# A change to a kernel

A Trainium2 kernel in Tile. Each change is traced through the code before it is run; then its result is given, and at the end why.

## The inputs

From the reference program:

~~~python
D_MODEL = 1024
BATCH = 1
SEQ = 512
DEPTH = 2
HEAD_DIM = 64
N_BRANCH = 4
BRANCH_WIDTH = D_MODEL // N_BRANCH
POOL_WINDOWS = (2, 4, 8, 16)
N_POOL_GROUPS = len(POOL_WINDOWS)
POOL_GROUP = BRANCH_WIDTH // N_POOL_GROUPS
CONV_K = 3
MOBA_HEADS = BRANCH_WIDTH // HEAD_DIM
MOBA_BLOCK = 256
MOBA_TOPK = 3
MOBA_Q_CHUNK = 64
FOX_HEADS = BRANCH_WIDTH // HEAD_DIM
FOX_Q_BLOCK = 128
D_FF = 4 * D_MODEL
ROPE_THETA = 500000.0
ROPE_DIM = HEAD_DIM // 4
ALPHA = (2 * DEPTH) ** 0.25
BETA = (8 * DEPTH) ** -0.25
LN_EPS = 1e-5
FORGET_BIAS_INIT = 2.0
IN_SPLIT_WIDTHS = (BRANCH_WIDTH,) * 10 + (FOX_HEADS, N_BRANCH * D_MODEL)
IN_WIDTH = 10 * BRANCH_WIDTH + FOX_HEADS + N_BRANCH * D_MODEL
FORGET_COL0 = 10 * BRANCH_WIDTH
kernel_name = "hybrid_parallel_pool_conv_moba_fox_block"
_drawn_inputs = setup_inputs
def setup_inputs(seed: int = 0) -> dict:
    key = jax.random.key(seed)
    ks = jax.random.split(key, 24)
    f32 = jnp.float32
    nrm = lambda k, shape, s: jax.random.normal(k, shape, f32) * s
    x = jax.random.normal(ks[0], (BATCH, SEQ, D_MODEL), f32)
    c = jax.random.normal(ks[1], (BATCH, D_MODEL), f32)
    offsets = jax.random.randint(ks[2], (BATCH, 1), 0, 1024, dtype=jnp.int32)
    positions = jnp.arange(SEQ, dtype=jnp.int32)[None, :] + offsets
    w_ada = nrm(ks[3], (DEPTH, D_MODEL, 6 * D_MODEL), D_MODEL ** -0.5)
    b_ada = nrm(ks[4], (DEPTH, 6 * D_MODEL), 0.01)
    w_in = nrm(ks[5], (DEPTH, D_MODEL, IN_WIDTH), D_MODEL ** -0.5)
    b_in_raw = nrm(ks[6], (DEPTH, IN_WIDTH), 0.01)
    forget_b = FORGET_BIAS_INIT + nrm(ks[7], (DEPTH, FOX_HEADS), 0.1)
    b_in = jnp.concatenate([b_in_raw[:, :FORGET_COL0], forget_b,
                            b_in_raw[:, FORGET_COL0 + FOX_HEADS:]], axis=-1)
    w_pool = nrm(ks[8], (DEPTH, N_POOL_GROUPS, POOL_GROUP, POOL_GROUP), POOL_GROUP ** -0.5)
    pool_scale = 1.0 + nrm(ks[9], (DEPTH, BRANCH_WIDTH), 0.02)
    conv_w = nrm(ks[10], (DEPTH, CONV_K, BRANCH_WIDTH), CONV_K ** -0.5)
    w_branch = nrm(ks[11], (DEPTH, N_BRANCH, BRANCH_WIDTH, D_MODEL), BRANCH_WIDTH ** -0.5)
    w_o = nrm(ks[12], (DEPTH, D_MODEL, D_MODEL), BETA * D_MODEL ** -0.5)
    ln1_g = 1.0 + nrm(ks[13], (DEPTH, D_MODEL), 0.02)
    ln1_b = nrm(ks[14], (DEPTH, D_MODEL), 0.02)
    w_up = nrm(ks[15], (DEPTH, D_MODEL, D_FF), D_MODEL ** -0.5)
    b_up = nrm(ks[16], (DEPTH, D_FF), 0.01)
    w_down = nrm(ks[17], (DEPTH, D_FF, D_MODEL), BETA * D_FF ** -0.5)
    ln2_g = 1.0 + nrm(ks[18], (DEPTH, D_MODEL), 0.02)
    ln2_b = nrm(ks[19], (DEPTH, D_MODEL), 0.02)
    return {"x": x, "c": c, "positions": positions, "w_ada": w_ada, "b_ada": b_ada,
            "w_in": w_in, "b_in": b_in, "w_pool": w_pool, "pool_scale": pool_scale,
            "conv_w": conv_w, "w_branch": w_branch, "w_o": w_o, "ln1_g": ln1_g, "ln1_b": ln1_b,
            "w_up": w_up, "b_up": b_up, "w_down": w_down, "ln2_g": ln2_g, "ln2_b": ln2_b}
def setup_inputs(seed=0):
    import zlib
    import numpy as np
    out = dict(_drawn_inputs(seed))
    spreads = {}
    factors = {'b_ada': 3.251, 'pool_scale': 22.263, 'b_up': 8.0}
    for name, (base, spread) in spreads.items():
        noise = np.random.default_rng([zlib.crc32(name.encode()), seed]).standard_normal(out[name].shape)
        drawn = base * np.exp(spread * noise) if base else spread * noise
        out[name] = __import__('jax').numpy.asarray(drawn.astype(out[name].dtype))
    for name, factor in factors.items():
        out[name] = (out[name] * factor).astype(out[name].dtype)
    return out
~~~

## The kernel

This version passes the check below. Lines that stand in the diff are not repeated here, as marked.

~~~python
from contextlib import ExitStack
import concourse.bass as bass
import concourse.tile as tile
from concourse import mybir
from concourse._compat import with_exitstack
F32 = mybir.dt.float32
F32R = mybir.dt.float32r
BF16 = mybir.dt.bfloat16
I32 = mybir.dt.int32
AF = mybir.ActivationFunctionType
ALU = mybir.AluOpType
AX = mybir.AxisListType
PSUM = bass.MemoryType.PSUM
P = 128
D = 1024
T = 512
NT = T // P
KD = D // P
DEPTH = 2
FF = 4096
ALPHA = (2 * DEPTH) ** 0.25
# ... lines 22 to 32 stand in the diff
    nc = tc.nc
    V, S, G, TE = nc.vector, nc.scalar, nc.gpsimd, nc.tensor
    cp = ctx.enter_context(tc.tile_pool(name="cp", bufs=1))
    up = ctx.enter_context(tc.tile_pool(name="up", bufs=UNITS))
    wp = ctx.enter_context(tc.tile_pool(name="wp", bufs=1))
    tp = ctx.enter_context(tc.tile_pool(name="tp", bufs=T2_BUFS))
    sp = ctx.enter_context(tc.tile_pool(name="sp", bufs=6))
    pp = ctx.enter_context(tc.tile_pool(name="pp", bufs=1, space=PSUM))
    cnt = [0]
    def nm(s):
        cnt[0] += 1
        return f"{s}_{cnt[0]}"
    def unit(shape=(P, 1024), dt=F32):
        return up.tile(list(shape), dt, tag="unit", name=nm("unit"))
    def t2(n=512, dt=F32):
        return tp.tile([P, n], dt, tag="t2", name=nm("t2"))
    def small(n=1, tag="s1"):
        return sp.tile([P, n], F32, tag=tag, name=nm("s"))
    PB = {"mm": 3, "br": 1, "S": 2, "tr": 2}
    def bank(tag):
        return pp.tile([P, 512], F32, tag=tag, name=nm("ps_" + tag), bufs=PB[tag])
    def rd(ap):
        return ap.bitcast(F32)
    def split(hi, lo, src):
        S.copy(hi, src)
        V.tensor_tensor(lo, src, rd(hi), op=ALU.subtract)
    def mm3(ps, wh, wl, ah, al, first, last):
        TE.matmul(ps, wh, ah, start=first, stop=False)
        TE.matmul(ps, wh, al, start=False, stop=False)
        TE.matmul(ps, wl, ah, start=False, stop=last)
    cst = cp.tile([P, NCONST], F32, name="cst")
    nc.sync.dma_start(cst, consts)
    ident = cst[:, C_IDENT:C_IDENT + P]
    identb = cp.tile([P, P], BF16, name="identb")
    maskb = cp.tile([P, P], BF16, name="maskb")
    tri = cp.tile([P, P], F32R, name="tri")
    rot = cp.tile([P, P], F32R, name="rot")
    ones = cp.tile([P, P], F32R, name="ones")
    onef = cp.tile([P, P], F32, name="onef")
    V.tensor_copy(identb, ident)
    V.tensor_copy(maskb, cst[:, C_MASK:C_MASK + P])
    V.tensor_copy(tri, cst[:, C_TRI:C_TRI + P])
    V.tensor_copy(rot, cst[:, C_ROT:C_ROT + P])
    G.memset(onef, 1.0)
    V.tensor_copy(ones, onef)
    mhalf = cp.tile([P, 1], F32, name="mhalf")
    G.memset(mhalf, -0.5)
    B_IN, B_GATE, B_UP, B_CONV, B_PS, B_C = 0, 18, 50, 82, 88, 90
    cols, hgate, qbias = [], [], []
    for l in range(DEPTH):
        st = unit()[:, 0:P]
        G.memset(st, 0.0)
        def rows(dst, src, n):
            nc.sync.dma_start(st[dst:dst + n, :], src.rearrange("(r p) -> r p", p=P))
        rows(B_IN, b_in[l, 0:2304], 18)
        rows(B_GATE, b_in[l, 2564:6660], 32)
        rows(B_UP, b_up[l], 32)
        nc.sync.dma_start(st[B_CONV:B_CONV + 6, :], conv_w[l].rearrange("k (t p) -> (k t) p", p=P))
        rows(B_PS, pool_scale[l], 2)
        rows(B_C, c[0], 8)
        ps = bank("tr")
        TE.transpose(ps[:, :P], st, ident)
        cl = cp.tile([P, P], F32, name=f"cols{l}")
        V.tensor_copy(cl, ps[:, :P])
        cols.append(cl)
        hg = cp.tile([P, 32], F32, name=f"hgate{l}")
        V.tensor_scalar(hg, cl[:, B_GATE:B_GATE + 32], 0.5, None, op0=ALU.mult)
        hgate.append(hg)
        qb = cp.tile([P, 18], F32, name=f"qb{l}")
        V.tensor_scalar(qb, cl[:, 0:18], 0.125, None, op0=ALU.mult)
        qbias.append(qb)
    scol = cp.tile([P, KD], F32, name="scol")
    cc0 = cols[0][:, B_C:B_C + KD]
# ... lines 106 to 113 stand in the diff
    V.tensor_copy(ang, posi)
    V.tensor_scalar(ang, ang, cst[:, C_INV:C_INV + 1], None, op0=ALU.mult)
    MAGIC = 12582912.0
    V.tensor_scalar(kk, ang, 0.15915494309189535, MAGIC, op0=ALU.mult, op1=ALU.add)
    V.tensor_scalar(kk, kk, MAGIC, None, op0=ALU.subtract)
    for part in (6.28125, 0.0019350051879882812, 3.0199159819812327e-07):
        V.scalar_tensor_tensor(ang, kk, -part, ang, op0=ALU.mult, op1=ALU.add)
    V.tensor_scalar(ang, ang, 3.1415925, -3.1415925, op0=ALU.min, op1=ALU.max)
    S.activation(SIN, ang, AF.Sin)
# ... lines 123 to 160 stand in the diff
        for _ in range(n):
            while pending:
                try:
                    next(pending[0])
                    break
                except StopIteration:
                    pending.pop(0)
# ... lines 168 to 216 stand in the diff
    def whl(shape):
        return wp.tile([P] + list(shape), F32R, tag="whl", name=nm("whl"), bufs=WHL_BUFS)
    def kcols(w, c0, n):
        return w[:, c0:c0 + n].rearrange("(k p) m -> p k m", p=P)
    def col_weights(w, c0, n=256):
        raw = load_raw((KD, n), [(lambda r: r, kcols(w, c0, n))])
        for j in range(n // P):
            t = whl((2, KD, P))
# ... lines 225 to 237 stand in the diff
                    heads.append((idx, ps, t))
                    if len(heads) == nh:
                        for i2, p2, tt in heads:
                            for k in range(KD):
# ... lines 242 to 254 stand in the diff
    def token_values(l, c0, n):
        w = w_in[l]
        vb = sp.tile([P, 260], F32, tag="vb", name=nm("vb"), bufs=2)
        nc.sync.dma_start(vb[:, :n], b_in[l:l + 1, c0:c0 + n].broadcast_to([P, n]))
        raw = load_raw((KD, n), [(lambda r: r, kcols(w, c0, n))])
        th, tl = whl((KD, n)), whl((KD, n))
        split(th, tl, raw)
        vh, vl = unit((P, NT, 256), F32R), unit((P, NT, 256), F32R)
        z = None
        if n > 256:
            z = small(16, "z")
        for i in range(NT):
            ps = bank("mm")
            cs = slice(i * P, (i + 1) * P)
            for k in range(KD):
                mm3(ps[:, :n], uT[:, k, 0, cs], uT[:, k, 1, cs], th[:, k], tl[:, k], k == 0, k == KD - 1)
            vt = t2()
            V.tensor_tensor(vt[:, :n], ps[:, :n], vb[:, :n], op=ALU.add)
            split(vh[:, i], vl[:, i], vt[:, 0:256])
            if z is not None:
                V.tensor_copy(z[:, 4 * i:4 * i + 4], vt[:, 256:260])
        return vh, vl, z
    def attention(qs, ks, vh, vl, bias):
        ys = []
        for pr in range(2):
            y = unit((P, 2, T), F32R)
            ys.append(y)
            for hh in range(2):
                h = 2 * pr + hh
                hp = slice(64 * hh, 64 * hh + 64)
                vs = slice(P * pr, P * pr + P)
                pta = unit((P, 2, 2, 256), F32R)
                ptb = [unit((P, 4, 256), F32R) for _ in range(2)]
                pts = [[pta[:, a], ptb[a]] for a in range(2)]
                for a in range(2):
                    G.memset(rd(pts[a][0][:, 1, 0:P]), 0.0)
                    G.memset(rd(pts[a][1][:, 3, 0:P]), 0.0)
                for i in range(NT):
                    nv = P * (i + 1)
                    n = max(256, nv)
                    qc = slice(i * P, (i + 1) * P)
                    sps = bank("S")
                    TE.matmul(sps[:, :n], qs[pr][hp, 0, qc], ks[pr][hp, 0, :n], start=True, stop=False)
                    TE.matmul(sps[:, qc], identb, maskb, start=False, stop=False)
                    if bias is not None:
                        hb = slice(32 * h, 32 * h + 32)
                        TE.matmul(sps[:, :n], bias[0][hb, qc], bias[1][hb, :n], start=False, stop=False,
                                  tile_position=(32 * h, 0))
                    TE.matmul(sps[:, :n], qs[pr][hp, 0, qc], ks[pr][hp, 1, :n], start=False, stop=False)
                    TE.matmul(sps[:, :n], qs[pr][hp, 1, qc], ks[pr][hp, 0, :n], start=False, stop=True)
                    mx, sm = small(), small()
                    V.reduce_max(mx, sps[:, :nv], axis=AX.X, negate=True)
                    pr_ = t2()
                    S.activation(pr_[:, :nv], sps[:, :nv], AF.Exp, bias=mx, accum_out=sm)
                    V.reciprocal(sm, sm)
                    V.tensor_scalar(pr_[:, :nv], pr_[:, :nv], sm, None, op0=ALU.mult)
                    tps = bank("tr")
                    for j in range(i + 1):
                        TE.transpose(tps[:, j * P:(j + 1) * P], pr_[:, j * P:(j + 1) * P], ident)
                    oc = slice((i % 2) * P, (i % 2) * P + P)
                    src = tps[:, :nv].rearrange("p (j q) -> p j q", q=P)
                    split(pts[0][i // 2][:, 0:i + 1, oc], pts[1][i // 2][:, 0:i + 1, oc], src)
                av = bank("mm")
                for half in range(2):
                    nj = 2 * half + 2
                    oc = slice(256 * half, 256 * half + 256)
                    for j in range(nj):
                        mm3(av[:, oc], vh[:, j, vs], vl[:, j, vs], pts[0][half][:, j], pts[1][half][:, j],
                            j == 0, j == nj - 1)
                split(y[hp, 0], y[hp, 1], av[hp, :])
        return ys
    def forget_rows(z):
        mn, e, s, s2, acc = (small(16, "lf") for _ in range(5))
        V.tensor_scalar(mn, z, 0.0, None, op0=ALU.min)
        S.activation(e, z, AF.Abs)
        S.activation(e, e, AF.Exp, scale=-1.0)
        V.tensor_scalar(s, e, 2.0, None, op0=ALU.add)
        V.reciprocal(s, s)
        V.tensor_tensor(s, s, e, op=ALU.mult)
        V.tensor_tensor(s2, s, s, op=ALU.mult)
        V.tensor_scalar(acc, s2, 1.0 / 15, None, op0=ALU.mult)
        for q in (13, 11, 9, 7, 5, 3):
            V.scalar_tensor_tensor(acc, acc, 1.0 / q, s2, op0=ALU.add, op1=ALU.mult)
        V.scalar_tensor_tensor(acc, acc, 1.0, s, op0=ALU.add, op1=ALU.mult)
        V.scalar_tensor_tensor(acc, acc, -2.0, mn, op0=ALU.mult, op1=ALU.add)
        lh = sp.tile([P, 16], F32R, tag="lh", name=nm("lh"), bufs=2)
        ll = sp.tile([P, 16], F32R, tag="lh", name=nm("ll"), bufs=2)
        V.tensor_copy(lh, acc)
        V.tensor_tensor(ll, acc, rd(lh), op=ALU.subtract)
        ps = bank("br")
        for i in range(NT):
            for j in range(i + 1):
                for a, lx in enumerate((lh, ll)):
                    TE.matmul(ps[:, 4 * i:4 * i + 4], tri if j == i else ones, lx[:, 4 * j:4 * j + 4],
                              start=(j == 0 and a == 0), stop=(j == i and a == 1))
        cum = small(16, "lf")
        V.tensor_copy(cum, ps[:, 0:16])
        ch = sp.tile([P, 16], F32R, tag="lh", name=nm("ch"), bufs=2)
        V.tensor_copy(ch, cum)
        c4 = cum.rearrange("p (i h) -> p i h", h=4)
        h4 = rd(ch).rearrange("p (i h) -> p i h", h=4)
        stg = unit((P, 2, NT, 4, 32))
        stq, stk = stg[:, 0], stg[:, 1]
        G.memset(stg, 0.0)
        G.memset(stq[:, :, :, 2:4], 1.0)
        G.memset(stk[:, :, :, 0:2], 1.0)
        V.tensor_copy(stq[:, :, :, 0], h4)
        V.tensor_tensor(stq[:, :, :, 1], c4, h4, op=ALU.subtract)
        V.tensor_scalar(stk[:, :, :, 2], stq[:, :, :, 0], -1.0, None, op0=ALU.mult)
        V.tensor_scalar(stk[:, :, :, 3], stq[:, :, :, 1], -1.0, None, op0=ALU.mult)
        res = unit((P, 2, T), F32R)
        for a in range(2):
            ps = bank("tr")
            for i in range(NT):
                TE.transpose(ps[:, i * P:(i + 1) * P], stg[:, a, i].rearrange("p h c -> p (h c)"), ident)
            S.copy(res[:, a], ps)
        return res[:, 0], res[:, 1]
    def out_project(w, nk, n_outer, act, finish):
        accs = []
        for tags in (("tr", "tr"), ("S", "S"), ("mm", "mm"), ("mm", "br")):
            accs.append([bank(t) for t in tags])
        def block(k, i, ah, al, wh, wl):
            cs = slice(i * P, (i + 1) * P)
            for h in range(2):
                ns = slice(h * 512, h * 512 + 512)
                mm3(accs[i][h], ah[:, cs], al[:, cs], wh[:, ns], wl[:, ns], k == 0, k == nk - 1)
        held = []
        raw = None
        for k in range(nk):
            if k % 2 == 0:
                raw = load_raw((2, 1024), [(lambda r: r, w[k * P:(k + 2) * P, :].rearrange("(a p) m -> p a m", p=P))])
            if k < n_outer:
                t = whl((2, 1024))
                wh, wl = t[:, 0], t[:, 1]
            else:
                wh, wl = unit(dt=F32R), unit(dt=F32R)
            split(wh, wl, raw[:, k % 2])
            ah, al = act(k)
            if k < n_outer:
                for i in range(NT):
                    block(k, i, ah, al, wh, wl)
            else:
                held.append((k, ah, al, wh, wl))
        for i in range(NT):
            for k, ah, al, wh, wl in held:
                block(k, i, ah, al, wh, wl)
            finish(i, accs[i])
    def bcast(row):
# ... lines 403 to 420 stand in the diff
        qk = [None] * 4
        def rotary_evac(idx, ps):
            scale = 0.125 if idx < 2 else 1.0
            b = (qbias[l] if idx < 2 else cl)[:, 8 + idx:9 + idx]
            qf = t2()
            S.activation(qf, ps, AF.Identity, bias=b, scale=scale)
            tmp = unit((P, 2, T), F32R)
            split(tmp[:, 0], tmp[:, 1], qf)
            rp = bank("S")
            TE.matmul(rp, rot, tmp[:, 0], start=True, stop=False)
            TE.matmul(rp, rot, tmp[:, 1], start=False, stop=True)
            a = t2()
            V.tensor_tensor(a, rp, SIN, op=ALU.mult)
            V.tensor_tensor(qf, qf, COS, op=ALU.mult)
            V.tensor_tensor(qf, qf, a, op=ALU.add)
# ... lines 436 to 442 stand in the diff
        def pool_evac(idx, ps):
            pe = t2(528)
            G.memset(pe[:, 0:16], 0.0)
            pv = pe[:, 16:528]
            S.activation(pv, ps, AF.Identity, bias=cl[:, idx:idx + 1])
            cur, w = pe, 1
            sums = {}
            for lvl in range(4 if idx else 2):
                nxt = t2(528)
                if lvl < 3:
                    G.memset(nxt[:, 0:16], 0.0)
                V.tensor_tensor(nxt[:, 16:528], cur[:, 16:528], cur[:, 16 - w:528 - w], op=ALU.add)
                cur, w = nxt, 2 * w
                sums[w] = nxt
            pooled = t2()
            for g in range(2):
                hp = slice(64 * g, 64 * g + 64)
                s = sums[(2, 4, 8, 16)[2 * idx + g]]
                V.scalar_tensor_tensor(pooled[hp, :], s[hp, 16:528], cst[hp, C_IW + idx:C_IW + idx + 1],
                                       pe[hp, 16:528], op0=ALU.mult, op1=ALU.subtract)
                V.tensor_tensor(pooled[hp, 0:16], s[hp, 16:32],
                                cst[hp, C_ICNT + 16 * idx:C_ICNT + 16 * idx + 16], op=ALU.mult)
                V.tensor_tensor(pooled[hp, 0:16], pooled[hp, 0:16], pe[hp, 16:32], op=ALU.subtract)
            ph = unit((P, 2, T), F32R)
            split(ph[:, 0], ph[:, 1], pooled)
            wr = t2()[:, 0:P]
            G.memset(wr, 0.0)
            for g in range(2):
                hp = slice(64 * g, 64 * g + 64)
                nc.sync.dma_start(wr[hp, hp], w_pool[l, 2 * idx + g])
            wh = t2(2 * P, F32R).rearrange("p (a m) -> p a m", a=2)
            split(wh[:, 0], wh[:, 1], wr)
            yp = bank("S")
            mm3(yp, wh[:, 0], wh[:, 1], ph[:, 0], ph[:, 1], True, True)
            y = unit((P, 2, T), F32R)
            sc = cl[:, B_PS + idx:B_PS + idx + 1]
            S.activation(y[:, 0], yp, AF.Identity, scale=sc)
            V.scalar_tensor_tensor(y[:, 1], yp, sc, rd(y[:, 0]), op0=ALU.mult, op1=ALU.subtract)
            y_pool[idx] = y
        project(w_in[l], [0], pool_evac, 0)
        y_conv = [None, None]
        cc, zz = [None, None], [None, None]
        def conv_evac(idx, ps):
            kind, t = idx // 2, idx % 2
            if kind == 0:
                cc[t] = t2()
                S.activation(cc[t], ps, AF.Identity, bias=cl[:, 4 + t:5 + t])
            elif kind == 1:
                v = t2(528)
                G.memset(v[:, 14:16], 0.0)
                V.scalar_tensor_tensor(v[:, 16:528], ps, cl[:, 6 + t:7 + t], cc[t], op0=ALU.add, op1=ALU.mult)
                z = t2()
                wc = [cl[:, B_CONV + 2 * j + t:B_CONV + 2 * j + t + 1] for j in range(3)]
                V.tensor_scalar(z, v[:, 16:528], wc[2], None, op0=ALU.mult)
                V.scalar_tensor_tensor(z, v[:, 15:527], wc[1], z, op0=ALU.mult, op1=ALU.add)
                V.scalar_tensor_tensor(z, v[:, 14:526], wc[0], z, op0=ALU.mult, op1=ALU.add)
                zz[t] = z
            else:
                yf = t2()
                V.scalar_tensor_tensor(yf, ps, cl[:, 2 + t:3 + t], zz[t], op0=ALU.add, op1=ALU.mult)
                y = unit((P, 2, T), F32R)
                split(y[:, 0], y[:, 1], yf)
                y_conv[t] = y
        project(w_in[l], [512, 768, 256], conv_evac, 0)
        merged = [unit((P, 2, T)) for _ in range(4)]
# ... lines 508 to 520 stand in the diff
                    tg = t2()
# ... lines 522 to 528 stand in the diff
                    else:
                        V.scalar_tensor_tensor(tg, tg, 1.0, bp, op0=ALU.add, op1=ALU.mult)
                        V.tensor_tensor(m, m, tg, op=ALU.add)
                    if n == 3:
                        hl = unit((P, 2, T), F32R)
# ... lines 534 to 540 stand in the diff
            q = unit((P, 2, T), F32R)
            if idx < 2:
                qf = t2()
                S.activation(qf, ps, AF.Identity, bias=qbias[l][:, 14 + idx:15 + idx], scale=0.125)
                split(q[:, 0], q[:, 1], qf)
            else:
                evac_split(q, ps, cl[:, 14 + idx:15 + idx])
            fqk[idx] = q
        vh, vl, z = token_values(l, 2304, 260)
        cqk = forget_rows(z)
        project(w_in[l], [1792, 2048], fox_evac, 0)
        y_fox = attention(fqk[0:2], fqk[2:4], vh, vl, cqk)
        gates(1, y_conv)
        gates(2, y_moba)
        gates(3, y_fox)
        ada_flush()
        gb, bb = bcast(ln1_g[l:l + 1, :]), bcast(ln1_b[l:l + 1, :])
        pending += [ada_chunk(l, 5)] + ([ada_chunk(l + 1, 0), ada_chunk(l + 1, 1)] if l + 1 < DEPTH else [])
        xn_ = [None] * NT
# ... lines 560 to 573 stand in the diff
        gb2, bb2 = bcast(ln2_g[l:l + 1, :]), bcast(ln2_b[l:l + 1, :])
        def h_hl(k):
# ... lines 576 to 590 stand in the diff
def _constants():
    import numpy as np
    p = np.arange(P)
    cst = np.zeros((P, NCONST), np.float32)
    cst[:, C_MASK:C_MASK + P] = np.where(p[None, :] > p[:, None], -1e38, 0.0)
    cst[:, C_TRI:C_TRI + P] = p[:, None] <= p[None, :]
    d = p % 64
    for m in range(P):
        if d[m] < 8:
            cst[m + 8, C_ROT + m] = -1.0
        elif d[m] < 16:
            cst[m - 8, C_ROT + m] = 1.0
    cst[:, C_IDENT:C_IDENT + P] = np.eye(P)
    t = np.arange(16)
    for idx in range(2):
        for g in range(2):
            w = (2, 4, 8, 16)[2 * idx + g]
            rows = slice(64 * g, 64 * g + 64)
            cst[rows, C_ICNT + 16 * idx:C_ICNT + 16 * idx + 16] = 1.0 / np.minimum(t + 1, w)
            cst[rows, C_IW + idx] = 1.0 / w
    inv = (500000.0 ** (-np.arange(0, 16, 2) / 16.0)).astype(np.float32)
    cst[:, C_INV] = np.where(d < 16, inv[d % 8], 0.0)
    return cst
def kernel(**inputs):
    import numpy as np
    import concourse.bacc as bacc
    from concourse.bass_utils import run_bass_kernel_spmd
    nc = bacc.Bacc("TRN2", target_bir_lowering=False, num_devices=1)
    arrays, args = {}, []
    for name in _INS:
        a = np.ascontiguousarray(inputs[name])
        arrays[f"in_{name}_dram"] = a
        args.append(nc.dram_tensor(f"in_{name}_dram", a.shape, mybir.dt.from_np(a.dtype), kind="ExternalInput").ap())
    cst = _constants()
    arrays["in_consts_dram"] = cst
    args.append(nc.dram_tensor("in_consts_dram", cst.shape, F32, kind="ExternalInput").ap())
    args.append(nc.dram_tensor("out_0_dram", (1, T, D), F32, kind="ExternalOutput").ap())
    with tile.TileContext(nc) as tc:
        decoder_kernel(tc, *args)
    r = run_bass_kernel_spmd(nc, [arrays], core_ids=[0])
    return r.results[0]["out_0_dram"]
~~~

## The check

Each version is built for the chip and then run in the instruction-level simulator with its race detector on. The run must end, and the outputs must be finite and agree with the reference within bounds. A version can fail by a data race, a semaphore race, a deadlock, NaN or inf, wrong values, a read of memory that it has not written, or a refusal by the build. The simulator fills memory that was never written with NaN and refuses most reads of bytes that still belong to an earlier tile. Tile gives a tile its slot at its first write; tiles of one tag take their slots in the order in which the code first writes them, while other ready work may be reordered; a deadlock over slots is found when the kernel is built.

## Change 1, to the kernel above

~~~diff
--- before.py
+++ after.py
@@ -22,11 +22,15 @@
 EPS = 1e-5
 C_MASK, C_TRI, C_ROT, C_IDENT, C_ICNT, C_IW, C_INV = 0, 128, 256, 384, 512, 544, 546
 NCONST = 547
-UNITS = 24
+UNITS = 23
 RAW_BUFS = 2
-WHL_BUFS = 3
-T2_BUFS = 7
-NH = 3
+WHL_BUFS = 4
+WHB_BUFS = 3
+AW_BUFS = 2
+T2_BUFS = 5
+NH = 4
+O_OUTER = 3
+D_OUTER = 27
 @with_exitstack
 def decoder_kernel(ctx, tc, x, c, positions, w_ada, b_ada, w_in, b_in, w_pool, pool_scale, conv_w,
                    w_branch, w_o, ln1_g, ln1_b, w_up, b_up, w_down, ln2_g, ln2_b, consts, out):
@@ -106,8 +110,8 @@
     S.activation(scol, cc0, AF.Tanh, scale=0.5)
     V.tensor_scalar(scol, scol, 1.0, 0.5, op0=ALU.add, op1=ALU.mult)
     V.tensor_tensor(scol, scol, cc0, op=ALU.mult)
-    COS = cp.tile([P, T], F32, name="COS")
-    SIN = cp.tile([P, T], F32, name="SIN")
+    cossin = unit((P, 2, T))
+    COS, SIN = cossin[:, 0], cossin[:, 1]
     posi = t2(dt=I32)
     nc.sync.dma_start(posi, positions.broadcast_to([P, T]))
     ang, kk = t2(), t2()
@@ -123,38 +127,47 @@
     S.activation(kk, ang, AF.Sin, scale=0.5)
     V.tensor_tensor(kk, kk, kk, op=ALU.mult)
     V.tensor_scalar(COS, kk, -2.0, 1.0, op0=ALU.mult, op1=ALU.add)
+    dp = ctx.enter_context(tc.tile_pool(name="dp", bufs=1, space=bass.MemoryType.DRAM))
+    xmid = dp.tile([T, D], F32, name="xmid")
+    csd = dp.tile([P, 2, T], F32, name="csd")
+    nc.sync.dma_start(csd, cossin)
     uT = wp.tile([P, KD, 2, T], F32R, name="uT")
     adac = [[None] * 6 for _ in range(DEPTH)]
     gate_row = [[None] * 6 for _ in range(DEPTH)]
+    def ada_cols(dst, ch, hl, n, ps, c0):
+        for t in range(n):
+            for a in range(2):
+                TE.matmul(ps[:, c0 + 2 * t:c0 + 2 * t + 2], hl[:, a, t * P:(t + 1) * P], ones[:, 0:2],
+                          start=(a == 0), stop=(a == 1))
+        V.tensor_scalar(dst, ps[:, c0:c0 + 2 * n], 1.0 if ch in (1, 4) else 0.0, None, op0=ALU.add)
     def ada_chunk(l, ch):
         acc = unit()
         G.memset(acc, 0.0)
         nc.sync.dma_start(acc[0:1, :], b_ada[l:l + 1, ch * D:(ch + 1) * D])
-        for k in range(0, KD, 2):
-            aw = load_raw((2, 1024), [(lambda r: r, w_ada[l, k * P:(k + 2) * P, ch * D:(ch + 1) * D]
-                                       .rearrange("(a p) m -> p a m", p=P))])
-            for a in range(2):
-                V.scalar_tensor_tensor(acc, aw[:, a], scol[:, k + a:k + a + 1], acc, op0=ALU.mult, op1=ALU.add)
-            yield
-        hl = wp.tile([P, 2, 1024], F32R, tag="whl", name=nm("ahl"), bufs=WHL_BUFS)
-        split(hl[:, 0], hl[:, 1], acc)
+        for h in range(2):
+            for k in range(KD):
+                aw = wp.tile([P, 512], F32, tag="aw", name=nm("aw"), bufs=AW_BUFS)
+                c0 = ch * D + h * 512
+                nc.sync.dma_start(aw, w_ada[l, k * P:(k + 1) * P, c0:c0 + 512])
+                a = acc[:, h * 512:h * 512 + 512]
+                V.scalar_tensor_tensor(a, aw, scol[:, k:k + 1], a, op0=ALU.mult, op1=ALU.add)
+                yield
+        hl = [unit((P, 2, 512), F32R) for _ in range(2)]
+        for h in range(2):
+            split(hl[h][:, 0], hl[h][:, 1], acc[:, h * 512:h * 512 + 512])
         if ch in (2, 5):
             row = unit()
             for h in range(2):
                 ps = bank("br")
-                cs = slice(h * 512, h * 512 + 512)
-                TE.matmul(ps, ones, hl[:, 0, cs], start=True, stop=False)
-                TE.matmul(ps, ones, hl[:, 1, cs], start=False, stop=True)
-                S.copy(row[:, cs], ps)
+                TE.matmul(ps, ones, hl[h][:, 0], start=True, stop=False)
+                TE.matmul(ps, ones, hl[h][:, 1], start=False, stop=True)
+                S.copy(row[:, h * 512:h * 512 + 512], ps)
             gate_row[l][ch] = row
         else:
             ps = bank("br")
-            for t in range(KD):
-                for a in range(2):
-                    TE.matmul(ps[:, 2 * t:2 * t + 2], hl[:, a, t * P:(t + 1) * P], ones[:, 0:2],
-                              start=(a == 0), stop=(a == 1))
             col = cp.tile([P, 2 * KD], F32, name=f"ada{l}_{ch}")
-            V.tensor_scalar(col, ps[:, 0:2 * KD], 1.0 if ch in (1, 4) else 0.0, None, op0=ALU.add)
+            for h in range(2):
+                ada_cols(col[:, KD * h:KD * h + KD], ch, hl[h], 4, ps, 8 * h)
             adac[l][ch] = col
     pending = []
     def ada_step(n=1):
@@ -168,49 +181,51 @@
     def ada_flush():
         while pending:
             ada_step()
-    def stats(r):
-        st = small(12, "bn")
-        V.bn_stats(st[:, 0:6], r[:, 0:512])
-        V.bn_stats(st[:, 6:12], r[:, 512:1024])
+    def finish_stats(st):
         mv = small(2, "mv")
         V.bn_aggr(mv, st.rearrange("p (a b) -> p a b", a=2))
         rstd = small()
         V.tensor_scalar(rstd, mv[:, 1:2], EPS, None, op0=ALU.add)
         G.tensor_tensor(rstd, rstd, mhalf, op=ALU.pow)
         return mv[:, 0:1], rstd
-    def modulate(l, sc, sh, xt, i):
-        mean, rstd = stats(xt)
+    HALF = [slice(0, 512), slice(512, 1024)]
+    def norm_tail(xt, grow, gb, bb, ps, last=False):
+        st = small(12, "bn")
+        for h in range(2):
+            cs = HALF[h]
+            V.tensor_tensor(ps[h], ps[h], grow[:, cs], op=ALU.mult)
+            V.scalar_tensor_tensor(xt[:, cs], xt[:, cs], ALPHA, ps[h], op0=ALU.mult, op1=ALU.add)
+            V.bn_stats(st[:, 6 * h:6 * h + 6], xt[:, cs])
+        mean, rstd = finish_stats(st)
+        st = small(12, "bn")
+        for h in range(2):
+            cs = HALF[h]
+            V.scalar_tensor_tensor(xt[:, cs], xt[:, cs], mean, gb[:, cs], op0=ALU.subtract, op1=ALU.mult)
+            V.scalar_tensor_tensor(xt[:, cs], xt[:, cs], rstd, bb[:, cs], op0=ALU.mult, op1=ALU.add)
+            if not last:
+                V.bn_stats(st[:, 6 * h:6 * h + 6], xt[:, cs])
+        return st
+    def modulate(l, sc, sh, xt, st, i):
+        mean, rstd = finish_stats(st)
         xn = unit()
-        V.tensor_scalar(xn, xt, mean, rstd, op0=ALU.subtract, op1=ALU.mult)
-        v = unit((P, KD, P))
         for h in range(2):
+            V.tensor_scalar(xn[:, HALF[h]], xt[:, HALF[h]], mean, rstd, op0=ALU.subtract, op1=ALU.mult)
             ps = bank("tr")
             for j in range(4):
                 k = 4 * h + j
                 TE.transpose(ps[:, j * P:(j + 1) * P], xn[:, k * P:(k + 1) * P], ident)
             for j in range(4):
                 k = 4 * h + j
-                S.activation(v[:, k, :], ps[:, j * P:(j + 1) * P], AF.Identity,
-                             bias=adac[l][sh][:, 2 * k:2 * k + 1], scale=adac[l][sc][:, 2 * k:2 * k + 1])
-        hi = uT[:, :, 0, i * P:(i + 1) * P]
-        V.tensor_copy(hi, v)
-        V.tensor_tensor(uT[:, :, 1, i * P:(i + 1) * P], v, rd(hi), op=ALU.subtract)
-    def residual_norm(xt, grow, gb, bb, ps):
-        t = unit()
-        for h in range(2):
-            cs = slice(h * 512, h * 512 + 512)
-            V.tensor_tensor(t[:, cs], ps[h], grow[:, cs], op=ALU.mult)
-        r = xt
-        V.scalar_tensor_tensor(r, xt, ALPHA, t, op0=ALU.mult, op1=ALU.add)
-        mean, rstd = stats(r)
-        V.scalar_tensor_tensor(r, r, mean, gb, op0=ALU.subtract, op1=ALU.mult)
-        V.scalar_tensor_tensor(r, r, rstd, bb, op0=ALU.mult, op1=ALU.add)
-        return r
-    def load_raw(shape, parts):
-        n = 1
-        for s in shape:
-            n *= s
-        raw = wp.tile([P] + list(shape), F32, tag="raw", name=nm("raw"), bufs=RAW_BUFS)
+                src, dst = ps[:, j * P:(j + 1) * P], xn[:, k * P:(k + 1) * P]
+                b, a = adac[l][sh][:, 2 * k:2 * k + 1], adac[l][sc][:, 2 * k:2 * k + 1]
+                if j % 2 == 0:
+                    S.activation(dst, src, AF.Identity, bias=b, scale=a)
+                else:
+                    V.tensor_scalar(dst, src, a, b, op0=ALU.mult, op1=ALU.add)
+            v = xn[:, HALF[h]].rearrange("p (k t) -> p k t", t=P)
+            split(uT[:, 4 * h:4 * h + 4, 0, i * P:(i + 1) * P], uT[:, 4 * h:4 * h + 4, 1, i * P:(i + 1) * P], v)
+    def load_raw(shape, parts, tag="raw"):
+        raw = wp.tile([P] + list(shape), F32, tag=tag, name=nm(tag), bufs=RAW_BUFS)
         for dst, src in parts:
             nc.sync.dma_start(dst(raw), src)
         return raw
@@ -225,13 +240,12 @@
             split(t[:, 0], t[:, 1], raw[:, :, j * P:(j + 1) * P])
             yield t
     def project(w, tiles, evac, nh):
-        work = []
+        heads = []
         for ci, c0 in enumerate(tiles):
             for j, t in enumerate(col_weights(w, c0)):
-                work.append(None)
                 idx = 2 * ci + j
-                ps = bank("mm")
                 if idx < nh:
+                    ps = bank("mm" if idx < PB["mm"] else "br")
                     for k in range(KD):
                         mm3(ps[:, 0:256], t[:, 0, k], t[:, 1, k], uT[:, k, 0, 0:256], uT[:, k, 1, 0:256],
                             k == 0, k == KD - 1)
@@ -242,13 +256,13 @@
                                 mm3(p2[:, 256:512], tt[:, 0, k], tt[:, 1, k], uT[:, k, 0, 256:512],
                                     uT[:, k, 1, 256:512], k == 0, k == KD - 1)
                             evac(i2, p2)
-                        heads.clear()
                 else:
+                    ps = bank("mm")
                     for k in range(KD):
                         mm3(ps, t[:, 0, k], t[:, 1, k], uT[:, k, 0], uT[:, k, 1], k == 0, k == KD - 1)
                     evac(idx, ps)
-                ada_step()
-    heads = []
+                ada_step(ada_rate[0])
+    ada_rate = [2]
     def evac_split(dst, ps, bias):
         S.activation(dst[:, 0], ps, AF.Identity, bias=bias)
         V.scalar_tensor_tensor(dst[:, 1], ps, bias, rd(dst[:, 0]), op0=ALU.add, op1=ALU.subtract)
@@ -403,18 +417,52 @@
         b = unit()
         nc.sync.dma_start(b, row.broadcast_to([P, 1024]))
         return b
-    dp = ctx.enter_context(tc.tile_pool(name="dp", bufs=1, space=bass.MemoryType.DRAM))
-    xmid = dp.tile([T, D], F32, name="xmid")
     xsrc = x[0]
     xs = []
     for i in range(NT):
         xt = unit()
         nc.sync.dma_start(xt, x[0, i * P:(i + 1) * P, :])
         xs.append(xt)
-    pending += [ada_chunk(0, 0), ada_chunk(0, 1)]
-    ada_flush()
-    for i in range(NT):
-        modulate(0, 1, 0, xs[i], i)
+    for xt in xs:
+        st = small(12, "bn")
+        for h in range(2):
+            V.bn_stats(st[:, 6 * h:6 * h + 6], xt[:, HALF[h]])
+        mean, rstd = finish_stats(st)
+        V.tensor_scalar(xt, xt, mean, rstd, op0=ALU.subtract, op1=ALU.mult)
+    def first_projection(w, tiles, evac):
+        n = 2 * len(tiles)
+        banks = [bank(t) for t in ("mm", "mm", "mm", "br", "S", "S")[:n]]
+        col = cp.tile([P, KD, 2, 2], F32, name="ada_first")
+        for k in range(KD):
+            acc = t2()[:, 0:256]
+            G.memset(acc, 0.0)
+            aw = load_raw((KD, 256), [(lambda r, q=q: r[:, :, q * P:(q + 1) * P], kcols(w_ada[0], q * D + k * P, P))
+                                      for q in range(2)])
+            for q in range(2):
+                nc.sync.dma_start(acc[0:1, q * P:(q + 1) * P], b_ada[0:1, q * D + k * P:q * D + k * P + P])
+            wt = whl((2, n // 2, 256))
+            raw = load_raw((n // 2, 256), [(lambda r, a=a: r[:, a], w[k * P:(k + 1) * P, c0:c0 + 256])
+                                           for a, c0 in enumerate(tiles)], "raw")
+            for kk in range(KD):
+                V.scalar_tensor_tensor(acc, aw[:, kk], scol[:, kk:kk + 1], acc, op0=ALU.mult, op1=ALU.add)
+            hl = t2(512, F32R).rearrange("p (a m) -> p a m", a=2)
+            split(hl[:, 0], hl[:, 1], acc)
+            ps = bank("tr")
+            for q in range(2):
+                ada_cols(col[:, k, q], q, hl[:, :, q * P:(q + 1) * P], 1, ps, 2 * q)
+            ps = bank("tr")
+            for i in range(NT):
+                TE.transpose(ps[:, i * P:(i + 1) * P], xs[i][:, k * P:(k + 1) * P], ident)
+            v = t2()
+            S.activation(v, ps, AF.Identity, bias=col[:, k, 0, 0:1], scale=col[:, k, 1, 0:1])
+            split(uT[:, k, 0], uT[:, k, 1], v)
+            split(wt[:, 0], wt[:, 1], raw)
+            for m in range(n):
+                ms = slice((m % 2) * P, (m % 2) * P + P)
+                mm3(banks[m], wt[:, 0, m // 2, ms], wt[:, 1, m // 2, ms], uT[:, k, 0], uT[:, k, 1],
+                    k == 0, k == KD - 1)
+        for m in range(n):
+            evac(m, banks[m])
     for l in range(DEPTH):
         pending += [ada_chunk(l, ch) for ch in (2, 3, 4)]
         cl = cols[l]
@@ -436,7 +484,13 @@
             q = unit((P, 2, T), F32R)
             split(q[:, 0], q[:, 1], qf)
             qk[idx] = q
-        project(w_in[l], [1024, 1280], rotary_evac, NH)
+        cossin = unit((P, 2, T))
+        COS, SIN = cossin[:, 0], cossin[:, 1]
+        nc.sync.dma_start(cossin, csd)
+        if l == 0:
+            first_projection(w_in[l], [1024, 1280], rotary_evac)
+        else:
+            project(w_in[l], [1024, 1280], rotary_evac, NH)
         vh, vl, _ = token_values(l, 1536, 256)
         y_moba = attention(qk[0:2], qk[2:4], vh, vl, None)
         y_pool = [None, None]
@@ -508,13 +562,15 @@
         mhl = [None] * KD
         def gates(n, ys):
             for dp in range(4):
-                raw = load_raw((KD + 2, 256), [
-                    (lambda r: r[:, 0:KD], kcols(w_in[l], 2564 + n * D + dp * 256, 256)),
-                    (lambda r: r[:, KD:], w_branch[l, n, :, dp * 256:dp * 256 + 256].rearrange("(k p) m -> p k m", p=P))])
+                raw = load_raw((KD, 256), [(lambda r: r, kcols(w_in[l], 2564 + n * D + dp * 256, 256))])
+                rawb = load_raw((2, 256), [(lambda r: r, w_branch[l, n, :, dp * 256:dp * 256 + 256]
+                                            .rearrange("(k p) m -> p k m", p=P))], "rawb")
                 for j in range(2):
                     d = 2 * dp + j
-                    t = whl((2, KD + 2, P))
+                    t = whl((2, KD, P))
                     split(t[:, 0], t[:, 1], raw[:, :, j * P:(j + 1) * P])
+                    tb = wp.tile([P, 2, 2, P], F32R, tag="whb", name=nm("whb"), bufs=WHB_BUFS)
+                    split(tb[:, 0], tb[:, 1], rawb[:, :, j * P:(j + 1) * P])
                     ps = bank("mm")
                     for k in range(KD):
                         mm3(ps, t[:, 0, k], t[:, 1, k], uT[:, k, 0], uT[:, k, 1], k == 0, k == KD - 1)
@@ -522,7 +578,7 @@
                     S.activation(tg, ps, AF.Tanh, bias=hgate[l][:, n * KD + d:n * KD + d + 1], scale=0.5)
                     bp = bank("br")
                     for k in range(2):
-                        mm3(bp, t[:, 0, KD + k], t[:, 1, KD + k], ys[k][:, 0], ys[k][:, 1], k == 0, k == 1)
+                        mm3(bp, tb[:, 0, k], tb[:, 1, k], ys[k][:, 0], ys[k][:, 1], k == 0, k == 1)
                     m = merged[dp][:, j]
                     if n == 0:
                         V.scalar_tensor_tensor(m, tg, 1.0, bp, op0=ALU.add, op1=ALU.mult)
@@ -534,7 +590,7 @@
                         S.activation(hl[:, 0], m, AF.Identity, scale=0.5)
                         V.scalar_tensor_tensor(hl[:, 1], m, 0.5, rd(hl[:, 0]), op0=ALU.mult, op1=ALU.subtract)
                         mhl[d] = hl
-                    ada_step()
+                    ada_step(ada_rate[0])
         gates(0, y_pool)
         fqk = [None] * 4
         def fox_evac(idx, ps):
@@ -560,14 +616,15 @@
         def finish1(i, ps):
             xt = unit()
             nc.sync.dma_start(xt, xsrc[i * P:(i + 1) * P, :])
-            xn_[i] = residual_norm(xt, gate_row[l][2], gb, bb, ps)
-            modulate(l, 4, 3, xn_[i], i)
-        out_project(w_o[l], KD, 5, lambda k: (mhl[k][:, 0], mhl[k][:, 1]), finish1)
+            xn_[i] = xt
+            st = norm_tail(xt, gate_row[l][2], gb, bb, ps)
+            modulate(l, 4, 3, xt, st, i)
+        out_project(w_o[l], KD, O_OUTER, lambda k: (mhl[k][:, 0], mhl[k][:, 1]), finish1)
         xs = xn_
         hts = [unit((P, 2, T)) for _ in range(FF // P // 2)]
         def up_evac(idx, ps):
             r = t2()
-            V.tensor_scalar(r, ps, cl[:, B_UP + idx:B_UP + idx + 1], 0.0, op0=ALU.add, op1=ALU.max)
+            S.activation(r, ps, AF.Relu, bias=cl[:, B_UP + idx:B_UP + idx + 1])
             S.activation(hts[idx // 2][:, idx % 2], r, AF.Square)
         project(w_up[l], list(range(0, FF, 256)), up_evac, NH)
         ada_flush()
@@ -576,15 +633,13 @@
             t = unit((P, 2, T), F32R)
             split(t[:, 0], t[:, 1], hts[k // 2][:, k % 2])
             return t[:, 0], t[:, 1]
-        xm_ = [None] * NT
         def finish2(i, ps):
-            xm_[i] = residual_norm(xs[i], gate_row[l][5], gb2, bb2, ps)
-            if l + 1 < DEPTH:
-                nc.sync.dma_start(xmid[i * P:(i + 1) * P, :], xm_[i])
-                modulate(l + 1, 1, 0, xm_[i], i)
-            else:
-                nc.sync.dma_start(out[0, i * P:(i + 1) * P, :], xm_[i])
-        out_project(w_down[l], FF // P, 27, h_hl, finish2)
+            last = l + 1 == DEPTH
+            st = norm_tail(xs[i], gate_row[l][5], gb2, bb2, ps, last)
+            nc.sync.dma_start((out[0] if last else xmid)[i * P:(i + 1) * P, :], xs[i])
+            if not last:
+                modulate(l + 1, 1, 0, xs[i], st, i)
+        out_project(w_down[l], FF // P, D_OUTER, h_hl, finish2)
         xsrc = xmid
 _INS = ["x", "c", "positions", "w_ada", "b_ada", "w_in", "b_in", "w_pool", "pool_scale", "conv_w",
         "w_branch", "w_o", "ln1_g", "ln1_b", "w_up", "b_up", "w_down", "ln2_g", "ln2_b"]
~~~

### Trace

1. The hunks in order.
- Constants: UNITS 24 to 23, WHL_BUFS 4, new WHB_BUFS and AW_BUFS, T2_BUFS 5, NH 4, O_OUTER 3, D_OUTER 27.
- COS and SIN move from `cp` into a "unit" tile, which is saved to DRAM `csd`.
- `ada_cols` is new. `ada_chunk` uses tag "aw", 16 yields, and two "unit" tiles for `hl` instead of one "whl" tile.
- `finish_stats`, `norm_tail` and `modulate` are rewritten, with PSUM written in place and `xn` reused. `load_raw` gets a tag.
- `project`: a local `heads`, with head banks mm, mm, mm, br, and two ada steps per tile.
- `first_projection` replaces the first modulate and the first projection of layer 0.
- In the loop, `cossin` is reloaded from `csd`.
- `gates` gets the tags "rawb" and "whb".
- `finish1`, `up_evac` and `finish2` are rewritten, and both `out_project` calls take named outer counts.

2. Space per partition, after the change.
- "unit" 23*4096 = 94208, raw 2*8192 = 16384, whl 4*8192 = 32768, whb 6144, rawb 4096, aw 4096, uT 32768, t2 5*2112 = 10560.
- `cp` is about 6816 and `sp` about 3776. The sum is about 211616.
- The Trainium skill's SBUF page gives about 208 KiB usable, 212992 bytes. By the same sums the old version takes about 211744, so the new total is slightly smaller. Space closes.

3. `first_projection`, k = 0.
- `aw` is (8, 256), with q = 0 in columns 0:128 and q = 1 in 128:256. `acc` row 0 takes both bias pieces after the memset.
- `ada_cols` sums over partitions through `ones`: q = 0 writes ps[:, 0:2], q = 1 writes 2:4. Each two-matmul group finishes before the next `start`, so clearing the bank's bits costs nothing.
- q = 1 gets +1.0 and serves as `scale`, q = 0 as `bias`.
- `banks` are mm, mm, mm, br, with m // 2 and `ms` matching idx = 2*ci + j. k = 7 stops the group, and then the evacuations run. The values agree.

4. Does `modulate` overwrite its source too early? `dst` is xn[:, k*P:(k+1)*P], which the transpose of k reads. The four transposes of a half precede its writes, and Tile orders write after read. ScalarE and VectorE read one bank of `ps`; Tile serializes two engines on one bank of a tensor. The skill's PSUM page calls that collision an error otherwise. It closes.

5. `norm_tail`: `V.tensor_tensor(ps[h], ps[h], grow[:, cs], op=ALU.mult)` has one PSUM input and a 4-byte PSUM output, which is legal. `xt` is then read with `ps[h]` as the only PSUM operand. The second `st` holds statistics of the normalized rows, which `modulate` consumes. In the last layer it is unwritten and unread.

6. Who writes `COS` and `SIN` for `rotary_evac`? The names are rebound before the first call in each layer, and the closure reads them at the call. The DMA from `csd` follows the setup write, tracked as a DRAM tile. It closes.

7. Tags "t2" and "whl". `pool_evac` with idx = 1 writes pe and four `nxt`, five slots; `pooled` takes the first `nxt`, whose last reader is the second sum. Heads hold four "whl" tiles of four, and `ada_chunk` no longer takes that tag. In a headed projection any "br" use of its comes after head 3's "br" tile is evacuated. No cycle here.

8. "unit" slots in the fox attention of layer 0. y_moba 2, y_conv 2, merged 4, vh and vl 2, forget rows 1, fqk 4, y 2, pta and ptb 3, gate row 1, ada `acc` 1: total 22. It fits in 23.

9. "unit" slots in the first `out_project`, O_OUTER 3. `held` keeps k = 3..7, 10 tiles of wh and wl, with 5 mhl still live, plus gate row, gb and bb: 18. At finish(2) three `xt` and one `xn` make 22. At finish(3) the held tiles are already consumed by the last block. It fits.

10. "unit" slots in the up projection. `hts` is 4096 // 128 // 2 = 16 tiles, and `xs` is the four `xt` of finish1, which finish2 reads. Chunk 5 ends on ada call 17, after about tile 8, when few `hts` are written, and leaves one `row`, `gate_row[l][5]`. The other two chunks end by about call 49, near tile 24, and leave only `cp` columns. At the end of the projection: 16 + 4 + 1 = 21 live.

11. Is a slot left for the down projection? `gb2, bb2 = bcast(...)` comes next, each `b = unit()` followed by its DMA write: 23 live, all slots taken. Then k = 0 of `out_project` calls `h_hl(0)`: `t = unit((P, 2, T), F32R)` and `split(t[:, 0], t[:, 1], hts[k // 2][:, k % 2])`. That first write needs a 24th slot.

12. Can any of the 23 be freed first?
- hts[0] is also read by `h_hl(1)`, whose own `t` is first written after t of k = 0. hts[1] to hts[15] are read later still.
- `xs`, `gate_row[l][5]`, `gb2` and `bb2` are read only in finish2, which runs after all k.
- Reordering cannot help: tiles of one tag are first written in code order, so gb2 and bb2 precede t.
- wh and wl for k < 27 come from "whl" and take no unit.

So t(0) waits for a release that lies behind t(0) itself. With 24 slots the same count leaves exactly one for t: k = 0 uses it, its matmuls release it, k = 1 takes it, and hts[0] is then freed. That agrees with the passing version.

13. The remaining places: `gates` with "whb" and "rawb" has three and two slots, each consumed within its own iteration. `up_evac` with Relu and a bias equals the old add and max. `finish2` stores `xs[i]` after the last norm write. None adds a fault.

14. Weighing. The slot cycle of steps 11 and 12 does not depend on the schedule and arises in layer 0 already, when slots are assigned in the build, before any value is computed. No other fault was found. The forecast is a deadlock over the "unit" slots.

Verdict before the run: it deadlocks (chance of passing: 5 in 100).

### Result

The version deadlocked.

~~~text
DeadlockException: Deadlock detected!
Tile rawb_1354_8475 (needed by I-8476, InstDMACopy from kernel.py::230) is waiting for a slot of tag 'rawb' of pool 'wp' (bufs=2); all of that tag's slots are held by rawb_1318_8250, rawb_1334_8348.
Tile whb_1327_8302 (needed by I-8303, InstTensorCopy from kernel.py::61) is waiting for a slot of tag 'whb' of pool 'wp' (bufs=3); all of that tag's slots are held by whb_1304_8157, whb_1311_8204, whb_1320_8255.
Tile aw_1082_6997 (needed by I-6998, InstDMACopy from kernel.py::151) is waiting for a slot of tag 'aw' of pool 'wp' (bufs=2); all of that tag's slots are held by aw_1078_6963, aw_1079_6966.
Tile unit_954_5736 (needed by I-5737, InstTensorCopy from kernel.py::61) is waiting for a slot of tag 'unit' of pool 'up' (bufs=23); all of that tag's slots are held by unit_712_4069, unit_722_4150, unit_732_4231, unit_742_4312, unit_752_4363, unit_753_4364, unit_754_4365, unit_755_4366, unit_756_4367, unit_757_4368, unit_758_4369, unit_759_4370, unit_760_4371, unit_761_4372, unit_762_4373, unit_763_4374, unit_764_4375, unit_765_4376, unit_766_4377, unit_767_4378, unit_819_4821, unit_942_5719, unit_943_5721.
Tile whl_963_5857 (needed by I-5858, InstTensorCopy from kernel.py::61) is waiting for a slot of tag 'whl' of pool 'wp' (bufs=4); all of that tag's slots are held by whl_953_5733, whl_955_5763, whl_958_5795, whl_960_5825.
Tile raw_972_5979 (needed by I-5980, InstDMACopy from kernel.py::230) is waiting for a slot of tag 'raw' of pool 'wp' (bufs=2); all of that tag's slots are held by raw_962_5855, raw_967_5917.
If the tiles on a line above must be live at the same time, raise bufs= for their tag or give some of them another tag.
  line 683, in kernel: with tile.TileContext(nc) as tc:
~~~

## Trying a fix

Steps 11 and 12 found it: unit_954, written by `split` at I-5737, is t(0) of `h_hl`. The 23 holders are four `xs`, sixteen `hts`, `gate_row[l][5]`, and unit_942 and unit_943, which are `gb2` and `bb2`. Loading that pair after hts[0] and hts[1] are released mends it.

~~~diff
--- before.py
+++ after.py
@@ -629,6 +629,8 @@
         project(w_up[l], list(range(0, FF, 256)), up_evac, NH)
         ada_flush()
-        gb2, bb2 = bcast(ln2_g[l:l + 1, :]), bcast(ln2_b[l:l + 1, :])
+        gbb2 = []
         def h_hl(k):
+            if k == 4:
+                gbb2.extend([bcast(ln2_g[l:l + 1, :]), bcast(ln2_b[l:l + 1, :])])
             t = unit((P, 2, T), F32R)
             split(t[:, 0], t[:, 1], hts[k // 2][:, k % 2])
@@ -636,5 +638,5 @@
         def finish2(i, ps):
             last = l + 1 == DEPTH
-            st = norm_tail(xs[i], gate_row[l][5], gb2, bb2, ps, last)
+            st = norm_tail(xs[i], gate_row[l][5], gbb2[0], gbb2[1], ps, last)
             nc.sync.dma_start((out[0] if last else xmid)[i * P:(i + 1) * P, :], xs[i])
             if not last:
~~~

At k = 0 now 21 slots are live, so two serve t. Before k = 4, hts[0] and hts[1] have had their last reads, and the pair takes their place. The tightest point is k = 31: seven fixed, twelve held, hts[15], wh, wl and t make 23; hts[15] then frees one slot for `xn`. Space is unchanged. Layer 1 resembles layer 0, which got this far. The remaining risk is a fault in layer 1 or in the values that the deadlock hid. Chance of passing: 85 in 100.

The patched version passed the check.

The pass confirms that 23 "unit" slots suffice once `gb2` and `bb2` wait until k = 4, and no second fault appeared in layer 1 or in the values. It does not prove any other hunk alone, and the patched version was not run on a chip. The patch cures the fault for the check and keeps the change. It gives up only loading these rows before the first four k. Step 9 counts room for `gb` and `bb`.

## Why change 1 failed

The message reports that every "unit" slot was held, and the code shows why none came free. A tile cannot be written while other tiles hold every slot of its tag, and no slot is released if each holder's last reader lies behind that write. The 24 slots of the passing kernel left one for `t`. `UNITS = 23` took it away, while `gb2` and `bb2` were still written before k = 0 although only `finish2` reads them.

On a chip. The build stops while the instructions are being ordered, so no program exists and nothing reaches a chip.

The trace in hindsight. The forecast was right; steps 10 to 12 decided it, and their counts hold. Step 2 is false in its sizes: `token_values` with n = 260 makes raw and whl tiles of 8\*260\*4 = 8320 bytes, so those tags take 16640 and 33280 bytes and the total is about 212384. That is larger than the old version's 211744, not smaller, though still below 212992. The last sentence of step 5 holds only for `finish2`: in the last layer `finish1` still writes and reads the second `st`. Neither slip bears on the deadlock.

The deadlocked build could not test the values of steps 3 to 6. The patched version keeps those lines, apart from how `finish2` names the two rows, and its outputs passed. Step 2's conclusion that space closes stands, since the patched version keeps every tile size and slot count and was built.

To carry over. When a change lowers a tag's `bufs` or makes more of its tiles live at once, take the points where most of them are live. At the first write of a new tile there, count the earlier tiles of that tag whose last use is in that same instruction or must come after it, including rows loaded early and tiles kept for the finish. The count must stay below `bufs`, both at a loop's first new tile and at its later ones.
